# Chunked delta-rule recurrence: state products and intra-chunk output products separated, with the steps, banks and semaphores of that phase rearranged

A Trainium2 kernel in raw Bass, reviewed for correctness before it was run.

## The reference

~~~python
import math
import jax, jax.numpy as jnp
from jax import lax
import numpy as np
D_MODEL = 1024
BATCH = 1
SEQ = 256
DEPTH = 2
PLE_DIM = 256
FOX_HEADS = 8
FOX_HEAD_DIM = 64
FOX_WIDTH = FOX_HEADS * FOX_HEAD_DIM
Q_BLOCK = 128
POOL_WINDOWS = (2, 4, 8, 16)
POOL_GROUPS = 4
POOL_GROUP_DIM = 128
POOL_WIDTH = POOL_GROUPS * POOL_GROUP_DIM
GDN_HEADS = 4
GDN_HEAD_DIM = 128
GDN_WIDTH = GDN_HEADS * GDN_HEAD_DIM
GDN_CONV = 4
GDN_CHUNK = 64
N_BRANCHES = 3
IN_SPLITS = (3 * FOX_WIDTH, FOX_HEADS, POOL_WIDTH, 3 * GDN_WIDTH, GDN_HEADS, GDN_HEADS, GDN_WIDTH, N_BRANCHES * D_MODEL)
IN_WIDTH = sum(IN_SPLITS)
PEER_HEADS = 8
PEER_KEYS = 128
PEER_N_EXPERTS = PEER_KEYS * PEER_KEYS
PEER_QUERY_DIM = 256
PEER_HALF = PEER_QUERY_DIM // 2
PEER_TOPK = 16
PEER_TOKEN_BLOCK = 128
DEEPNORM_ALPHA = (2 * DEPTH) ** 0.25
DEEPNORM_BETA = (8 * DEPTH) ** -0.25
LN_EPS = 1e-5
RMS_EPS = 1e-6
L2_EPS = 1e-6
kernel_name = "hybrid_fox_pool_gdn_peer_deepnorm"
def layer_norm(x, g, b):
    xf = x.astype(jnp.float32)
    mu = jnp.mean(xf, axis=-1, keepdims=True)
    var = jnp.mean(jnp.square(xf - mu), axis=-1, keepdims=True)
    return ((xf - mu) * lax.rsqrt(var + LN_EPS) * g.astype(jnp.float32) + b.astype(jnp.float32)).astype(x.dtype)
def forgetting_attention(q, k, v, f_logit):
    B, S, H, Dh = q.shape
    nb = S // Q_BLOCK
    cum = jnp.cumsum(jax.nn.log_sigmoid(f_logit.astype(jnp.float32)), axis=1)
    cum_k = cum.transpose(0, 2, 1)[:, :, None, :]
    kpos = jnp.arange(S)
    scale = FOX_HEAD_DIM ** -0.5
    qb = q.reshape(B, nb, Q_BLOCK, H, Dh).transpose(1, 0, 2, 3, 4)
    cb = cum.reshape(B, nb, Q_BLOCK, H).transpose(1, 0, 3, 2)
    starts = jnp.arange(nb) * Q_BLOCK
    def block(args):
        qi, ci, start = args
        s = jnp.einsum('bqhd,bkhd->bhqk', qi, k).astype(jnp.float32) * scale
        s = s + ci[..., None] - cum_k
        qpos = start + jnp.arange(Q_BLOCK)
        causal = qpos[:, None] >= kpos[None, :]
        s = jnp.where(causal, s, -jnp.inf)
        pr = jax.nn.softmax(s, axis=-1).astype(v.dtype)
        return jnp.einsum('bhqk,bkhd->bqhd', pr, v)
    out = lax.map(block, (qb, cb, starts))
    return out.transpose(1, 0, 2, 3, 4).reshape(B, S, H * Dh)
def multiscale_pool(xp, w_pool, pool_scale):
    B, S, _ = xp.shape
    xg = xp.reshape(B, S, POOL_GROUPS, POOL_GROUP_DIM).astype(jnp.float32)
    cs = jnp.concatenate([jnp.zeros_like(xg[:, :1]), jnp.cumsum(xg, axis=1)], axis=1)
    t = jnp.arange(S)
    windows = jnp.array(POOL_WINDOWS, dtype=jnp.int32)
    lo = jnp.maximum(t[:, None] + 1 - windows[None, :], 0)
    grp = jnp.arange(POOL_GROUPS)[None, :]
    win_sum = cs[:, 1:] - cs[:, lo, grp, :]
    count = (t[:, None] + 1 - lo).astype(jnp.float32)
    pooled = win_sum / count[None, :, :, None] - xg
    mixed = jnp.einsum('bsgc,gcd->bsgd', pooled, w_pool.astype(jnp.float32))
    out = mixed.reshape(B, S, POOL_WIDTH) * pool_scale.astype(jnp.float32)
    return out.astype(xp.dtype)
def causal_depthwise_conv(x, w):
    C = x.shape[-1]
    return lax.conv_general_dilated(x, w.astype(x.dtype), window_strides=(1,), padding=[(GDN_CONV - 1, 0)],
                                    dimension_numbers=('NWC', 'WIO', 'NWC'), feature_group_count=C)
def l2norm(x):
    return x * lax.rsqrt(jnp.sum(x * x, axis=-1, keepdims=True) + L2_EPS)
def gated_delta_rule(q, k, v, g, beta):
    B, S, H, D = q.shape
    C = GDN_CHUNK
    n = S // C
    def chunks(a):
        a = a.reshape((B, n, C, H) + a.shape[3:])
        return jnp.moveaxis(a, 3, 1)
    q = chunks(q) * (D ** -0.5)
    k = chunks(k)
    v = chunks(v)
    g = jnp.cumsum(chunks(g), axis=-1)
    beta = chunks(beta)
    k_beta = k * beta[..., None]
    v_beta = v * beta[..., None]
    tri_strict = jnp.tril(jnp.ones((C, C), dtype=bool), -1)
    tri_incl = jnp.tril(jnp.ones((C, C), dtype=bool))
    def decay(mask):
        return jnp.exp(jnp.where(mask, g[..., :, None] - g[..., None, :], -jnp.inf))
    L = jnp.einsum('bhnid,bhnjd->bhnij', k_beta, k) * decay(tri_strict)
    eye = jnp.eye(C, dtype=jnp.float32)
    T = lax.linalg.triangular_solve(eye + L, jnp.broadcast_to(eye, L.shape), left_side=True, lower=True,
                                    unit_diagonal=True)
    u = T @ v_beta
    w = T @ (k_beta * jnp.exp(g)[..., None])
    a_intra = jnp.einsum('bhnid,bhnjd->bhnij', q, k) * decay(tri_incl)
    g_last = g[..., -1]
    def step(state, xs):
        q_c, k_c, u_c, w_c, a_c, g_c, gl = xs
        v_new = u_c - w_c @ state
        o = (q_c * jnp.exp(g_c)[..., None]) @ state + a_c @ v_new
        k_dec = k_c * jnp.exp(gl[..., None] - g_c)[..., None]
        state = state * jnp.exp(gl)[..., None, None] + jnp.einsum('bhcd,bhce->bhde', k_dec, v_new)
        return state, o
    xs = tuple(jnp.moveaxis(a, 2, 0) for a in (q, k, u, w, a_intra, g, g_last))
    s0 = jnp.zeros((B, H, D, D), dtype=jnp.float32)
    _, o = lax.scan(step, s0, xs)
    return o.transpose(1, 0, 3, 2, 4).reshape(B, S, H, D)
def gated_deltanet(qkv, b_logit, a_logit, z, conv_w, a_log, dt_bias, norm_g):
    B, S, _ = qkv.shape
    act = jax.nn.silu(causal_depthwise_conv(qkv, conv_w)).astype(jnp.float32)
    q, k, v = jnp.split(act, 3, axis=-1)
    q = l2norm(q.reshape(B, S, GDN_HEADS, GDN_HEAD_DIM))
    k = l2norm(k.reshape(B, S, GDN_HEADS, GDN_HEAD_DIM))
    v = v.reshape(B, S, GDN_HEADS, GDN_HEAD_DIM)
    beta = jax.nn.sigmoid(b_logit.astype(jnp.float32))
    g = -jnp.exp(a_log.astype(jnp.float32)) * jax.nn.softplus(a_logit.astype(jnp.float32) + dt_bias.astype(jnp.float32))
    o = gated_delta_rule(q, k, v, g, beta)
    o = o * lax.rsqrt(jnp.mean(o * o, axis=-1, keepdims=True) + RMS_EPS) * norm_g.astype(jnp.float32)
    o = o * jax.nn.silu(z.astype(jnp.float32).reshape(B, S, GDN_HEADS, GDN_HEAD_DIM))
    return o.reshape(B, S, GDN_WIDTH).astype(qkv.dtype)
def token_mixer(h, w_in, fox_fb, pool_w, pool_scale, gdn_conv, gdn_a_log, gdn_dt_bias, gdn_norm, w_branch, w_out):
    B, S, _ = h.shape
    proj = h @ w_in
    offsets = [int(o) for o in np.cumsum(IN_SPLITS)[:-1]]
    fox_qkv, fox_f, pool_in, gdn_qkv, gdn_b, gdn_a, gdn_z, gates = jnp.split(proj, offsets, axis=-1)
    fq, fk, fv = [t.reshape(B, S, FOX_HEADS, FOX_HEAD_DIM) for t in jnp.split(fox_qkv, 3, axis=-1)]
    branch_a = forgetting_attention(fq, fk, fv, fox_f + fox_fb)
    branch_b = multiscale_pool(pool_in, pool_w, pool_scale)
    branch_c = gated_deltanet(gdn_qkv, gdn_b, gdn_a, gdn_z, gdn_conv, gdn_a_log, gdn_dt_bias, gdn_norm)
    branches = jnp.stack([branch_a, branch_b, branch_c], axis=2)
    to_model = jnp.einsum('bsnw,nwd->bsnd', branches, w_branch)
    gate = jax.nn.sigmoid(gates.reshape(B, S, N_BRANCHES, D_MODEL))
    merged = jnp.sum(gate * to_model, axis=2)
    return merged @ w_out
def peer_ffn(h, w_q, sub_k1, sub_k2, u_tab, v_tab):
    B, S, D = h.shape
    q = (h @ w_q).reshape(B, S, PEER_HEADS, 2, PEER_HALF)
    s1 = jnp.einsum('bshd,hnd->bshn', q[..., 0, :], sub_k1).astype(jnp.float32)
    s2 = jnp.einsum('bshd,hnd->bshn', q[..., 1, :], sub_k2).astype(jnp.float32)
    v1, i1 = lax.top_k(s1, PEER_TOPK)
    v2, i2 = lax.top_k(s2, PEER_TOPK)
    cand_s = (v1[..., :, None] + v2[..., None, :]).reshape(B, S, PEER_HEADS, PEER_TOPK * PEER_TOPK)
    cand_i = (i1[..., :, None] * PEER_KEYS + i2[..., None, :]).reshape(B, S, PEER_HEADS, PEER_TOPK * PEER_TOPK)
    top_s, pos = lax.top_k(cand_s, PEER_TOPK)
    idx = jnp.take_along_axis(cand_i, pos, axis=-1)
    wts = jax.nn.softmax(top_s, axis=-1).astype(h.dtype)
    n_blk = (B * S) // PEER_TOKEN_BLOCK
    xt = h.reshape(n_blk, PEER_TOKEN_BLOCK, D)
    it = idx.reshape(n_blk, PEER_TOKEN_BLOCK, PEER_HEADS, PEER_TOPK)
    wt = wts.reshape(n_blk, PEER_TOKEN_BLOCK, PEER_HEADS, PEER_TOPK)
    def block(args):
        xb, ib, wb = args
        u_sel = u_tab[ib]
        act = jax.nn.gelu(jnp.einsum('thkd,td->thk', u_sel, xb), approximate=False)
        return jnp.einsum('thk,thkd->td', act * wb, v_tab[ib])
    out = lax.map(block, (xt, it, wt))
    return out.reshape(B, S, D)
def setup_inputs(seed: int = 0) -> dict:
    key = jax.random.key(seed)
    ks = jax.random.split(key, 26)
    f32 = jnp.float32
    nrm = lambda k, shape, s: jax.random.normal(k, shape, f32) * s
    dt = jnp.exp(jax.random.uniform(ks[9], (DEPTH, GDN_HEADS), f32, math.log(1e-3), math.log(1e-1)))
    return {
        "x": nrm(ks[0], (BATCH, SEQ, D_MODEL), 1.0),
        "p": nrm(ks[1], (DEPTH, BATCH, SEQ, PLE_DIM), 1.0),
        "w_in": nrm(ks[2], (DEPTH, D_MODEL, IN_WIDTH), D_MODEL ** -0.5),
        "fox_fb": 3.0 + nrm(ks[3], (DEPTH, FOX_HEADS), 0.5),
        "pool_w": nrm(ks[4], (DEPTH, POOL_GROUPS, POOL_GROUP_DIM, POOL_GROUP_DIM), POOL_GROUP_DIM ** -0.5),
        "pool_scale": 1.0 + nrm(ks[5], (DEPTH, POOL_WIDTH), 0.1),
        "gdn_conv": nrm(ks[6], (DEPTH, GDN_CONV, 1, 3 * GDN_WIDTH), GDN_CONV ** -0.5),
        "gdn_a_log": jnp.log(jax.random.uniform(ks[7], (DEPTH, GDN_HEADS), f32, 1.0, 16.0)),
        "gdn_dt_bias": dt + jnp.log(-jnp.expm1(-dt)),
        "gdn_norm": 1.0 + nrm(ks[8], (DEPTH, GDN_HEAD_DIM), 0.05),
        "w_branch": nrm(ks[10], (DEPTH, N_BRANCHES, FOX_WIDTH, D_MODEL), FOX_WIDTH ** -0.5),
        "w_out": nrm(ks[11], (DEPTH, D_MODEL, D_MODEL), D_MODEL ** -0.5 * DEEPNORM_BETA),
        "ln1_g": 1.0 + nrm(ks[12], (DEPTH, D_MODEL), 0.05),
        "ln1_b": nrm(ks[13], (DEPTH, D_MODEL), 0.02),
        "peer_wq": nrm(ks[14], (DEPTH, D_MODEL, PEER_HEADS * PEER_QUERY_DIM), D_MODEL ** -0.5),
        "peer_k1": nrm(ks[15], (DEPTH, PEER_HEADS, PEER_KEYS, PEER_HALF), PEER_HALF ** -0.5),
        "peer_k2": nrm(ks[16], (DEPTH, PEER_HEADS, PEER_KEYS, PEER_HALF), PEER_HALF ** -0.5),
        "peer_u": nrm(ks[17], (DEPTH, PEER_N_EXPERTS, D_MODEL), D_MODEL ** -0.5),
        "peer_v": nrm(ks[18], (DEPTH, PEER_N_EXPERTS, D_MODEL), DEEPNORM_BETA),
        "ple_gate": nrm(ks[19], (DEPTH, D_MODEL, D_MODEL), D_MODEL ** -0.5),
        "ple_proj": nrm(ks[20], (DEPTH, PLE_DIM, D_MODEL), PLE_DIM ** -0.5 * DEEPNORM_BETA),
        "ln2_g": 1.0 + nrm(ks[21], (DEPTH, D_MODEL), 0.05),
        "ln2_b": nrm(ks[22], (DEPTH, D_MODEL), 0.02),
    }
def reference(x, p, w_in, fox_fb, pool_w, pool_scale, gdn_conv, gdn_a_log, gdn_dt_bias, gdn_norm, w_branch, w_out,
              ln1_g, ln1_b, peer_wq, peer_k1, peer_k2, peer_u, peer_v, ple_gate, ple_proj, ln2_g, ln2_b):
    h = x
    for i in range(DEPTH):
        mix = token_mixer(h, w_in[i], fox_fb[i], pool_w[i], pool_scale[i], gdn_conv[i], gdn_a_log[i],
                          gdn_dt_bias[i], gdn_norm[i], w_branch[i], w_out[i])
        h = layer_norm(DEEPNORM_ALPHA * h + mix, ln1_g[i], ln1_b[i])
        ffn = peer_ffn(h, peer_wq[i], peer_k1[i], peer_k2[i], peer_u[i], peer_v[i])
        ple = jax.nn.sigmoid(h @ ple_gate[i]) * (p[i] @ ple_proj[i])
        h = layer_norm(DEEPNORM_ALPHA * h + ffn + ple, ln2_g[i], ln2_b[i])
    return h
_drawn_inputs = setup_inputs
def setup_inputs(seed=0):
    import zlib
    import numpy as np
    out = dict(_drawn_inputs(seed))
    spreads = {}
    factors = {}
    for name, (base, spread) in spreads.items():
        noise = np.random.default_rng([zlib.crc32(name.encode()), seed]).standard_normal(out[name].shape)
        drawn = base * np.exp(spread * noise) if base else spread * noise
        out[name] = __import__('jax').numpy.asarray(drawn.astype(out[name].dtype))
    for name, factor in factors.items():
        out[name] = (out[name] * factor).astype(out[name].dtype)
    return out
~~~

## The kernel before

This version passed the check below.

Parts that the change does not touch are left out, as marked.

~~~python
import itertools
from contextlib import ExitStack
import numpy as np
import concourse.bass as bass
from concourse import mybir
F32 = mybir.dt.float32
F32R = mybir.dt.float32r
U32 = mybir.dt.uint32
ALU = mybir.AluOpType
ACT = mybir.ActivationFunctionType
AX_X = mybir.AxisListType.X
P = 128
D = 1024
KT = D // P
T = 256
NB = T // P
DEPTH = 2
PLE = 256
FH, FD = 8, 64
GH, GD = 4, 128
CHUNK = 64
WINDOWS = (2, 4, 8, 16)
CONV = 4
BW = 512
EH, KEYS, TOPK = 8, 128, 16
NE = KEYS * KEYS
ALPHA = (2 * DEPTH) ** 0.25
LN_EPS, RMS_EPS, L2_EPS = 1e-5, 1e-6, 1e-6
MASKED = -1e30
LEVELS = 6
LEAD_RUNS = ((0, 2, 0, 8), (2, 6, 0, 2))
REST_RUNS = ((0, 1, 8, 8), (2, 2, 2, 3), (4, 1, 2, 1), (8, 8, 0, 1))
NLEAD = sum(n * w for _, n, _, w in LEAD_RUNS)
NCAND = NLEAD + sum(n * w for _, n, _, w in REST_RUNS)
PIECE = 1024
RAWS, HIS = 7, 6
C_ID, C_TRI, C_ONES, C_BTRI, C_AFTER, C_ZERO, C_CMASK = (i * P for i in range(7))
C_DMASK = 7 * P + 32
C_CID = C_DMASK + CHUNK
C_LEV = C_CID + CHUNK
C_BAND = C_LEV + LEVELS * CHUNK
C_IOTA = C_BAND + 3 * 4 * P
C_SIGN = C_IOTA + 64
NCONST = C_SIGN + 48
Q_CONV, Q_PSC, Q_NORM = 0, 48, 52
Q_BIAS, Q_ALOG = 56, 72
Q_WS = 80
Q_PW = Q_WS + KT * 16
Q_PT = Q_PW + 512
NPARAM = Q_PT + 2 * T
RING = 8
RANKS = EH * TOPK
AHEAD = 2
SELECT_LINKS = 27
HALF = TOPK // 2
ROW_LINKS = TOPK
def steps():
# ... lines 58 to 73 left out
    halves = [("wide", i, j, b) for i in range(3) for j in range(4) for b in range(2)][3:]
    def gated(n):
        out = []
        for step in [halves.pop(0) for _ in range(n)]:
            out += [step] + ([("wide_out", step[1], step[3])] if step[2] == 3 and step[1] < 2 else [])
        return out
    def attend(k):
        out = [("shares", *divmod(k - 1, 4))] if 1 <= k < 9 else []
        out += [("fo", *divmod(k - 3, 4))] if k >= 3 else []
        out += [("pt", *divmod(k - 2, 4))] if 2 <= k < 10 else []
        return out + (fs(*divmod(k, 4)) if k < 8 else [])
    def exponentials(k):
        return [("exps", *divmod(k, 4))] if k < 8 else []
    for lev in range(1, LEVELS):
        s += [("y", lev, b) for b in range(2)] + attend(lev - 1) + gated(1) + exponentials(lev - 1)
        s += ([("ty", lev), ("uy", lev)] if lev < LEVELS - 1 else [("uy", lev, b) for b in range(2)]) + gated(2)
    s += [("uv", 0), ("uv", 1), ("wT", 0), ("wT", 1)] + attend(5)
    for n in range(4):
        b, c = n // 2, n % 2
        s += [("vn", b, c)] + exponentials(5 + n) + gated(1) + [("o", b, c)]
        s += [("dS", b, c)] + attend(6 + n) + (gated(1) if n < 2 else attend(9)) if n < 3 else attend(10)
    assert not halves
    s += [("late",), ("wide_out", 2, 0), ("wide_out", 2, 1), ("onorm", 0), ("onorm", 1)]
    for group in gate(1) + br(0) + br(1) + [gate(2)[0], [("oT", 0), ("oT", 1)], gate(2)[1]]:
        s += group
    s += br(2)[0] + [("br", 2, 1, 0), ("mT", 0, 0), ("mT", 1, 0), ("br", 2, 1, 1), ("mT", 0, 1)]
    s += [("outa", 0), ("mT", 1, 1), ("outa", 1)]
    s += [("out", 0, 0), ("out", 0, 1), ("out", 1, 0), ("stats", 0), ("ln1", 0), ("out", 1, 1)]
    s += [("h1T", 0, 0), ("h1T", 0, 1), ("stats", 1), ("ln1", 1), ("wq0", 0), ("sc", 0, 0)]
    s += [("h1T", 1, 0), ("h1T", 1, 1), ("select", 0), ("wq0", 1), ("sc", 1, 0), ("texp", 0)]
# ... lines 104 to 118 left out
NO_BANK = {"outa", "wide", "wide_out", "late", "o", "shares", "exps", "softplus", "onorm", "stats", "ln1", "ln2", "select", "texp", "wqh", "pgw", "row", "experts"}
STEPS = steps()
def rows_later(kinds, rows):
    out, held = [], []
    first = STEPS.index(("wqh", 1, 0))
# ... lines 124 to 134 left out
def first_products(L):
    turns = [[("hT", b, q) for q in range(2)] for b in range(2)]
    def products(b, js):
        return [("poolw", b, j) for j in js]
    if L:
# ... lines 140 to 145 left out
PE_STEPS = [first_products(L) for L in range(DEPTH)]
ACT_STEPS = rows_later(("wq", "sc", "pp", "pg"), 1)
DVE_STEPS = rows_later(("pg",), 2)
FILLS = [s for s in STEPS if s[0] not in NO_BANK]
NBANK = 6
# ... lines 151 to 179 left out
GROUPS = group_list()
GROUP_OF = {step: i for i, g in enumerate(GROUPS) for step in g[0]}
PIECES = [(i, j) for i, g in enumerate(GROUPS) for j in range(len(g[2]))]
SPLIT_PIECES = [(i, j) for i, j in PIECES if GROUPS[i][1]]
QUERY_PIECES = [[(GROUP_OF[("wq", hd // 2, hd % 2) if hd else ("wq0", 0)], j) for j in range(2)] for hd in range(EH)]
KEY_PIECES = [(GROUP_OF["sc", 0, 1], j) for j in range(2)]
PROJECTION_PIECES = [(GROUP_OF["pp", 0, 0], j) for j in range(2)]
EXTRAS = QUERY_PIECES[4] + QUERY_PIECES[5] + PROJECTION_PIECES
EXTRAS += QUERY_PIECES[3] + QUERY_PIECES[6] + QUERY_PIECES[7] + QUERY_PIECES[1] + QUERY_PIECES[2] + QUERY_PIECES[0] + KEY_PIECES
RING_PIECES = [piece for piece in PIECES if piece not in EXTRAS]
COUNTED = [(i, j) for i, j in RING_PIECES if GROUPS[i][2][j] is None]
# ... lines 191 to 206 left out
SPLIT_AT = dense_splits(False)
LO_SPLIT_AT = dense_splits(True)
def build(nc, x, weights, params, lnrows, consts, experts, cum_rows, out):
    with ExitStack() as ctx:
        def sb(name, cols, dt=F32):
            return ctx.enter_context(nc.sbuf_tensor(name, [P, cols], dt))
        def sem(name):
            return ctx.enter_context(nc.semaphore(name))
# ... lines 215 to 218 left out
        def two_ways(name, cols):
            with nc.sbuf_tensor(name + "_r", [P, cols], F32R) as rounded:
# ... lines 221 to 264 left out
        DT = at(5120, 512).rearrange("p (b n) -> p b n", b=2)
# ... lines 266 to 304 left out
        psum = ctx.enter_context(nc.psum_tensor("psum", [P, NBANK, 512], F32))
        acc = ctx.enter_context(nc.psum_tensor("acc", [P, D], F32))
# ... lines 307 to 318 left out
        def band(kind, g):
            return cst[:, C_BAND + (4 * kind + g) * P:][:, 0:P]
        def heads(ap, n=GH):
            return ap.rearrange("p (h d) -> p h d", h=n)
        def over(ap, n):
# ... lines 324 to 335 left out
        bank_drained = [sem(f"bank_drained{i}") for i in range(NBANK)]
        dve_step, act_step = sem("dve_step"), sem("act_step")
        sp_neg, sp_exp, sp_one, sp_ln, logs_ready = (sem(n) for n in ("sp_neg", "sp_exp", "sp_one", "sp_ln", "logs_ready"))
        ecum_ready, dt_ready, conv_ready, silu_ready = (sem(n) for n in ("ecum_ready", "dt_ready", "conv_ready", "silu_ready"))
        sq_ready, ss_ready, rs_ready = (sem(n) for n in ("sq_ready", "ss_ready", "rs_ready"))
        u_init, x1_ready, x_ready = (sem(n) for n in ("u_init", "x1_ready", "x_ready"))
        fmax_ready, fexp_ready = sem("fmax_ready"), sem("fexp_ready")
        cum_out, ckeys_in, cdiag_in, cmask_added = (sem(n) for n in ("cum_out", "ckeys_in", "cdiag_in", "cmask_added"))
        shares_ready = sem("shares_ready")
        vnew_ready, o_filled, o_ready = (sem(n) for n in ("vnew_ready", "o_filled", "o_ready"))
        oss_ready, ors_ready, on_ready = (sem(n) for n in ("oss_ready", "ors_ready", "on_ready"))
        merged_ready, var_ready, rstd_ready = (sem(n) for n in ("merged_ready", "var_ready", "rstd_ready"))
        h1_half, h1_ready, h2_ready = sem("h1_half"), sem("h1_ready"), sem("h2_ready")
        top_ready, texp_ready, idx_ready, wts_ready = (sem(n) for n in ("top_ready", "texp_ready", "idx_ready", "wts_ready"))
        slot_in = [sem(f"slot_in{i}") for i in range(RING)]
        wide_filled, wide_drained, late_ready = (sem(n) for n in ("wide_filled", "wide_drained", "late_ready"))
        idx_staged, wts_staged = sem("idx_staged"), sem("wts_staged")
        dot_ready, dot_used, diag_ready, row_used = (sem(n) for n in ("dot_ready", "dot_used", "diag_ready", "row_used"))
        acc_filled, acc_drained, base_ready = sem("acc_filled"), sem("acc_drained"), sem("base_ready")
# ... lines 355 to 357 left out
        def place(L, step):
            n = L * len(FILLS) + FILLS.index(step)
            return n % NBANK, n // NBANK
        def bank(L, step):
            return psum[:, place(L, step)[0], :]
        def filled(L, step):
            b, use = place(L, step)
            return bank_filled[b], use + 1
# ... lines 366 to 370 left out
        def landed(L, n):
            return slot_in[n % RING], 16 * (L * NB * RANKS // RING + n // RING + 1)
        def new_values(L, n):
            return (vnew_ready, 3 * L + n) if n else drained(L, ("uv", 0))
        def half_rows(c):
            return slice(c * CHUNK, (c + 1) * CHUNK)
        def loaded(L, piece):
# ... lines 378 to 427 left out
        POOL_LO = [(0, 1), (0, 3)]
        def first_group(L):
            return [(L, (0, j)) for j in range(len(GROUPS[0][2]))] if L < DEPTH else []
        HI_STEPS = [st for st in FILLS if st[0] in ("hT", "mT", "poolmix", "fo", "oT")]
# ... lines 432 to 557 left out
        def _(pe):
# ... lines 559 to 622 left out
            def turn(L, b, q):
                bk, use = place(L, ("hT", b, q))
                if use:
                    pe.wait_ge(bank_drained[bk], use)
                if L:
                    pe.wait_ge(h2_ready, (L - 1) * NB + b + 1)
                else:
                    pe.wait_ge(x_in[b], 16)
                for j in range(4):
                    last = tp(psum[:, bk, j * P:(j + 1) * P], h[:, b, (4 * q + j) * P:(4 * q + j + 1) * P], ident)
                last.then_inc(bank_filled[bk], 1)
            ends = [None, None]
            def across(L, banks, left, right, swap, width=CHUNK):
                for hd in range(GH):
                    cs = slice(hd * CHUNK, (hd + 1) * CHUNK)
                    for b in range(2):
                        for c in range(2):
                            rows, made = half_rows(c), half_rows(1 - c if swap[b] else c)
                            at_b = b * T if width == CHUNK else 0
                            to = slice(at_b + hd * width, at_b + (hd + 1) * width)
                            yield mm(bank(L, banks[b])[made, to], left[rows, b, cs], right(rows, b, cs), start=True, stop=True)
            def chunk_inverse(L, step):
                kind = step[0]
                level = 0 if kind in ("t0", "uv") else step[1]
                made = [step, ("uy", level)] if kind == "ty" else [step[:-1] + (b,) for b in range(2)]
                for st in made:
                    bk, use = place(L, st)
                    if use:
                        pe.wait_ge(bank_drained[bk], use)
                if kind == "t0":
                    pe.wait_ge(*dense_consts(L))
                    pe.wait_ge(u_init, L * NB + NB)
                elif kind == "y" and level == 1:
                    pe.wait_ge(x1_ready, L * NB + NB)
                    for b in range(2):
                        pe.wait_ge(*drained(L, ("t0", b)))
                elif kind == "y":
                    pe.wait_ge(x_ready, (L * (LEVELS - 2) + level - 1) * NB)
                    pe.wait_ge(*drained(L, ("ty", level - 1)))
                elif kind == "uv":
                    for b in range(2):
                        pe.wait_ge(*drained(L, ("uy", LEVELS - 1, b)))
                else:
                    for b in range(2):
                        pe.wait_ge(*drained(L, ("y", level, b)))
                    if level > 1:
                        pe.wait_ge(*drained(L, ("uy", level - 1)))
                if kind == "t0":
                    products = across(L, made, Um, lambda rows, b, cs: cident[rows, :], (0, 1))
                elif kind == "y":
                    products = across(L, made, Xm, lambda rows, b, cs: Tm[rows, b, cs], (0, 1))
                elif kind == "uv":
                    products = across(L, made, Um, lambda rows, b, cs: vb[rows, b, 2 * cs.start:2 * cs.stop], (0, 1), P)
                elif kind == "uy":
                    products = across(L, made, Ym, lambda rows, b, cs: Um[rows, b, cs], (0, 1))
                else:
                    t_products = across(L, [step] * 2, Um, lambda rows, b, cs: Ym[rows, b, cs], (0, 0))
                    u_products = across(L, made[1:] * 2, Ym, lambda rows, b, cs: Um[rows, b, cs], (1, 1))
                    products = itertools.chain.from_iterable(zip(t_products, u_products))
                products = list(products)
                ends[0], ends[1] = products[-2 if kind == "ty" else -3], products[-1]
                ends[0].then_inc(bank_filled[place(L, step)[0]], 1)
            for L in range(DEPTH):
                for step in PE_STEPS[L]:
# ... lines 687 to 690 left out
                    if kind == "poolw":
                        _, b, j = step
                        bk, use = place(L, ("pool", b))
                        if j == 0:
                            if use:
                                pe.wait_ge(bank_drained[bk], use)
                            for q in range(2):
                                pe.wait_ge(*drained(L, ("hT", b, q)))
                        token_major(L, GROUP_OF["pool", b], [j], hT, [(psum[:, bk, :], b)], KT, False, 0)
                        if j == 3:
                            ends[b].then_inc(bank_filled[bk], 1)
                        elif b:
                            read(L, GROUP_OF["pool", b], j, ends[b])
# ... lines 704 to 745 left out
                    if kind == "wqh":
                        bk, use = place(L, ("wq",) + step[1:])
                        pe.wait_ge(bank_drained[bk], use)
                        query_half(L, GROUP_OF[("wq",) + step[1:]], psum[:, bk, :], 0)
                        continue
                    if kind == "pgw":
                        _, c, j = step
                        blocks = []
                        for b in range(2):
                            bk, use = place(L, ("pg", c, b))
                            if j == 0:
                                pe.wait_ge(bank_drained[bk], use)
                            blocks.append((psum[:, bk, :], b))
                        embedding_piece(L, GROUP_OF["pg", c, 0], j, blocks)
                        if j == 3:
                            for b in range(2):
                                ends[b].then_inc(bank_filled[place(L, ("pg", c, b))[0]], 1)
                        continue
                    if kind == "wide":
# ... lines 765 to 771 left out
                    if kind == "outa":
                        j = step[1]
                        halves = []
                        for b in range(NB):
                            bk, use = place(L, ("out", 0, b))
                            pe.wait_ge(bank_drained[bk], use)
                            pe.wait_ge(*drained(L, ("mT", b, 0)))
                            halves.append((psum[:, bk, :], b))
                        token_major(L, GROUP_OF["out", 0, 0], [j], hT, halves, KT, False, 0)
                        read(L, GROUP_OF["out", 0, 0], j, ends[1])
                        continue
                    if kind == "o":
                        _, b, c = step
                        n = 2 * b + c
                        rows = slice(c * CHUNK, (c + 1) * CHUNK)
                        pe.wait_ge(*new_values(L, n))
                        for hd in range(GH):
                            cs, own = slice(hd * P, (hd + 1) * P), slice(hd * CHUNK, (hd + 1) * CHUNK)
                            last = mm(bank(L, ("vn", b, c))[CHUNK:P, cs], att[rows, b, own], vnew[rows, b, cs], start=not n, stop=True, skip_group_check=True)
                        last.then_inc(o_filled, 1)
                        continue
                    if kind in ("t0", "y", "ty", "uy", "uv"):
                        if step[-1] == 1 and kind != "ty" or kind == "uy" and step[1] < LEVELS - 1:
                            ends[1].then_inc(bank_filled[place(L, step)[0]], 1)
                        else:
                            chunk_inverse(L, step)
                        continue
                    if kind in NO_BANK:
                        continue
                    bk, use = place(L, step)
                    ps = psum[:, bk, :]
# ... lines 803 to 806 left out
                    if both and step[-1]:
                        ends[1].then_inc(bank_filled[bk], 1)
                        continue
                    if use:
                        pe.wait_ge(bank_drained[bk], use)
                    if both:
                        other = step[:-1] + (1,)
# ... lines 814 to 895 left out
                    elif kind == "wT":
                        for b in range(2):
                            pe.wait_ge(*drained(L, ("uy", LEVELS - 1, b)))
                        for b in range(2):
                            for hd in range(GH):
                                cs = slice(hd * CHUNK, (hd + 1) * CHUNK)
                                for ps2, c in blocks:
                                    rows = half_rows(c)
                                    ends[c] = mm(ps2[:, b * T + hd * CHUNK:b * T + (hd + 1) * CHUNK], kbe[rows, b, hd * P:(hd + 1) * P], Um[rows, b, cs], start=True, stop=True)
                    elif kind == "vn":
                        _, b, c = step
                        n = 2 * b + c
                        rows = slice(c * CHUNK, (c + 1) * CHUNK)
                        pe.wait_ge(*drained(L, ("wT", c)))
                        if n == 0:
                            pe.sem_inc(bank_filled[bk], 1)
                            continue
                        pe.wait_ge(*drained(L, ("dS", (n - 1) // 2, (n - 1) % 2)))
                        for hd in range(GH):
                            cs = slice(hd * P, (hd + 1) * P)
                            t0 = (2 * hd + c) * P
                            last = mm(ps[:, cs], pairs[:, b, t0:t0 + P], Sm[:, n % 2, cs], start=hd == 0, stop=False, skip_group_check=True)
                    elif kind == "dS":
                        _, b, c = step
                        rows = slice(c * CHUNK, (c + 1) * CHUNK)
                        pe.wait_ge(*new_values(L, 2 * b + c))
                        for hd in range(GH):
                            cs = slice(hd * P, (hd + 1) * P)
                            last = mm(ps[:, cs], kdec[rows, b, cs], vnew[rows, b, cs], start=True, stop=True)
                    elif kind == "oT":
                        b = step[1]
# ... lines 927 to 985 left out
                    if both:
                        last = ends[0]
                    last.then_inc(bank_filled[bk], 1)
        @block.scalar
        def _(act):
            AC = nc.scalar.activation
# ... lines 992 to 1016 left out
            def columns_hi(L, b, q):
                hi, _ = split_target(("hT", b, q))
                act.wait_ge(*filled(L, ("hT", b, q)))
                AC(hi, bank(L, ("hT", b, q)).rearrange("p (k t) -> p k t", k=4), ACT.Copy).then_inc(act_hi_ready, 1)
            act.sem_inc(dot_used, TOPK)
            for L in range(DEPTH):
                for step in ACT_STEPS:
# ... lines 1024 to 1066 left out
                        n = L * 4 + (step[1] if kind == "ln1" else 2 + step[1]) + 1
                        act.wait_ge(var_ready, n)
                        inv_sqrt(rstd[:, :], mv[:, 1:2], mv[:, 1:2], rstd_ready)
                        if step == ("ln2", 1):
                            for piece in first_group(L + 1)[2:]:
                                split_hi(*piece)
                        continue
                    if kind == "o":
                        _, b, c = step
                        rows = slice(c * CHUNK, (c + 1) * CHUNK)
                        act.wait_ge(o_filled, 4 * L + 2 * b + c + 1)
                        made = bank(L, ("vn", b, c))[CHUNK:P, :]
                        AC(om[rows, b, :], made, ACT.Copy).then_inc(o_ready, 1)
                        act.wait_ge(o_ready, 4 * L + 2 * b + c + 1)
                        act.sem_inc(drained(L, ("vn", b, c))[0], 1)
                        continue
                    if kind == "exps":
                        _, b, hp = step
                        act.wait_ge(fmax_ready, L * 8 + b * 4 + hp + 1)
                        for j in range(2):
                            hd = 2 * hp + j
                            e = fE[:, hp % 2, j, 0:(b + 1) * P]
                            AC(e, e, ACT.Exp, bias=fmax[:, b, hd:hd + 1], accum_out=fsum[:, b, hd:hd + 1]).then_inc(fexp_ready, 1)
                        continue
# ... lines 1091 to 1155 left out
                    if step == ("t4", 0, 0):
                        for b in range(NB):
                            act.wait_ge(*drained(L, ("gbc", b)))
                            AC(DT[:, b, :], DT[:, b, :], ACT.Exp).then_inc(dt_ready, 1)
                            AC(egl[:, b, :], glast[:, b, :], ACT.Exp).then_inc(dt_ready, 1)
                    ps = bank(L, step)
                    bk, use = place(L, step)
                    done = bank_drained[bk]
                    if kind in ("small", "lt", "at", "ty", "uy", "dS", "br", "out") or step == ("h1T", 0, 1):
                        continue
                    if kind == "cum":
                        b = step[1]
                        act.wait_ge(*drained(L, step))
                        AC(ecum[:, b, :], cpos[:, b, :], ACT.Exp).then_inc(ecum_ready, 1)
                        continue
                    if kind in ("gbc", "vn"):
                        continue
                    if kind == "tr":
                        _, k3, b = step
                        if k3 < 2:
                            n = L * 4 + b * 2 + k3 + 1
                            act.wait_ge(*filled(L, step))
                            if n > 1:
                                act.wait_ge(ss_ready, n - 1)
                            if step == ("tr", 0, 0):
# ... lines 1181 to 1185 left out
                    if kind == "fs":
                        continue
                    act.wait_ge(*filled(L, step))
                    if step in HI_STEPS:
                        hi, _ = split_target(step)
# ... lines 1191 to 1271 left out
        def _(dve):
            TT, TS, STT, CP = nc.vector.tensor_tensor, nc.vector.tensor_scalar, nc.vector.scalar_tensor_tensor, nc.vector.tensor_copy
# ... lines 1274 to 1362 left out
            def split_lo(L, piece):
                n, s = split_number(L, piece), raw_slot(L, piece)
                dve.wait_ge(w_hi_ready, n + 1)
                TT(w_lo[:, s, :], raw[:, s, :], w_hi[:, n % HIS, :].bitcast(F32), ALU.subtract).then_inc(w_lo_ready, 1)
            def columns_lo(L, b, q):
                step = ("hT", b, q)
                hi, lo = split_target(step)
                dve.wait_ge(act_hi_ready, hi_count(L, step))
                TT(lo, bank(L, step).rearrange("p (k t) -> p k t", k=4), hi.bitcast(F32), ALU.subtract).then_inc(bank_drained[place(L, step)[0]], 1)
            dve.sem_inc(diag_ready, 1)
            for L in range(DEPTH):
                for step in DVE_STEPS:
                    kind = step[0]
                    for piece in LO_SPLIT_AT.get(step, ()):
                        split_lo(L, piece)
                    if kind == "hT":
                        if L == 0 or step[1]:
                            columns_lo(L, *step[1:])
                        continue
# ... lines 1382 to 1402 left out
                        dve.wait_ge(sp_ln, L + 1)
                        link(TT(spz, spl, spz, ALU.add))
                        link(TT(spd, spd, spz, ALU.mult))
                        link(STT(logs, spy, 0.0, spd, ALU.max, ALU.add))
                        STT(logs[:, :, 8:12], logs[:, :, 8:12], -1.0, each(aexp[:, :], 2), ALU.mult, ALU.mult).then_inc(logs_ready, 1)
                        continue
                    if kind == "onorm":
                        b = step[1]
                        o = heads(om[:, b, :])
                        dve.wait_ge(o_ready, 4 * L + 2 * b + 2)
                        link(TT(heads(osq), o, o, ALU.mult))
                        link(nc.vector.tensor_reduce(oss[:, b, :], heads(osq), AX_X, ALU.add))
                        TS(oss[:, b, :], oss[:, b, :], 1.0 / GD, RMS_EPS, ALU.mult, ALU.add).then_inc(oss_ready, 1)
                        dve.wait_ge(ors_ready, L * NB + b + 1)
                        link(TT(o, o, over(ors[:, b, :], GD), ALU.mult))
                        dve.wait_ge(late_ready, 2 * L + 1)
                        TT(o, o, heads(zs[:, b, :]), ALU.mult).then_inc(on_ready, 1)
                        continue
                    if kind == "shares":
# ... lines 1422 to 1553 left out
                    elif step == ("h1T", 0, 1):
                        dve.wait_ge(*filled(L, step))
                        CP(h1w[:, 4:8, 0:P], ps.rearrange("p (k t) -> p k t", k=4)).then_inc(done, 1)
                    elif kind == "small":
                        dve.wait_ge(*filled(L, step))
                        TT(sm[:, step[1], :], ps[:, 0:16], par[:, Q_BIAS:Q_BIAS + 16], ALU.add).then_inc(done, 1)
                    elif kind == "cum":
                        b = step[1]
                        dve.wait_ge(*filled(L, step))
                        TS(cneg[:, b, :], ps[:, 0:12], -1.0, None, ALU.mult)
                        CP(cpos[:, b, :], ps[:, 8:16]).then_inc(done, 1)
                    elif kind == "gbc":
                        b = step[1]
                        dve.wait_ge(*drained(L, ("cum", b)))
                        dve.wait_ge(*filled(L, step))
                        dve.wait_ge(*dense_consts(L))
                        CP(glast[:, b, :].rearrange("p (h c) -> p c h", h=4), ps[:, T:T + 8].rearrange("p (c h) -> p c h", c=2))
                        for hd in range(GH):
                            cs = slice(hd * CHUNK, (hd + 1) * CHUNK)
                            last = STT(DT[:, b, cs], ps[:, cs], cneg[:, b, 8 + hd:9 + hd], dmask, ALU.add, ALU.add)
                        last.then_inc(done, 1)
                    elif kind == "tr":
                        _, k3, b = step
                        if k3 < 2:
# ... lines 1578 to 1582 left out
                            if k3 == 0:
                                dve.wait_ge(ecum_ready, L * NB + b + 1)
                                if b:
                                    dve.wait_ge(*filled(L, ("t4", 3, 0)))
                            dve.wait_ge(rs_ready, n)
                            if k3 == 0:
# ... lines 1589 to 1596 left out
                        else:
                            dve.wait_ge(*filled(L, step))
                            outs = ((vb[:, b, :], beta[:, b, :]),)
                        for dst, scale in outs:
                            last = TT(heads(dst), heads(ps), over(scale, GD), ALU.mult)
                        last.then_inc(done, 1)
                    elif kind == "lt":
                        b = step[1]
                        dve.wait_ge(*dense_consts(L))
                        dve.wait_ge(dt_ready, 2 * (L * NB + b + 1))
                        dve.wait_ge(*filled(L, step))
                        TT(lt[:, b, :], ps[:, 0:T], DT[:, b, :], ALU.mult).then_inc(done, 1)
                        dve.wait_ge(*drained(L, step))
                        link(TT(heads(Um[:, b, :]), heads(lt[:, b, :]), each(lev(0), GH), ALU.mult))
                        TT(heads(Xm[:, b, :]), heads(lt[:, b, :]), each(lev(1), GH), ALU.mult).then_inc(x1_ready, 1)
                        TT(heads(Um[:, b, :]), heads(Um[:, b, :]), each(cident, GH), ALU.add).then_inc(u_init, 1)
                    elif kind == "at":
                        b = step[1]
                        dve.wait_ge(*filled(L, step))
                        TT(att[:, b, :], ps[:, 0:T], DT[:, b, :], ALU.mult).then_inc(done, 1)
                    elif kind in ("ty", "uy"):
                        dve.wait_ge(*filled(L, step))
                        made = ps.rearrange("p (b n) -> p b n", b=2)
                        if kind == "ty":
                            last = TT(Tm, Tm, made, ALU.add)
                        elif step == ("uy", LEVELS - 1, 0):
                            last = TT(Um[:, 0, :], Um[:, 0, :], made[:, 0, :], ALU.add)
                        else:
                            bs = slice(1 if step[1] == LEVELS - 1 else 0, 2)
                            for c in range(2):
                                rows = half_rows(c)
                                last = TT(Um[rows, bs, :], Um[rows, bs, :], made[half_rows(1 - c), bs, :], ALU.add)
                        last.then_inc(done, 1)
                    elif kind == "vn":
                        _, b, c = step
                        if b + c:
                            rows = half_rows(c)
                            dve.wait_ge(*drained(L, ("uv", b)))
                            dve.wait_ge(*filled(L, step))
                            TT(vnew[rows, b, :], vnew[rows, b, :], ps[0:CHUNK, :], ALU.add).then_inc(vnew_ready, 1)
                    elif kind == "dS":
                        _, b, c = step
                        n = 2 * b + c
                        dve.wait_ge(*filled(L, step))
                        if n == 0:
                            last = CP(Sm[:, 1, :], ps)
                        else:
                            for hd in range(GH):
                                cs = slice(hd * P, (hd + 1) * P)
                                last = STT(Sm[:, (n + 1) % 2, cs], Sm[:, n % 2, cs], egl[:, b, 2 * hd + c:2 * hd + c + 1], ps[:, cs], ALU.mult, ALU.add)
                        last.then_inc(done, 1)
                    elif kind == "fs":
                        _, b, hp, j = step
                        w = (b + 1) * P
                        hd = 2 * hp + j
                        if j == 0 and hp == 0:
                            dve.wait_ge(cmask_added, 2 * L + b + 1)
                        dve.wait_ge(*filled(L, step))
                        if j == 0 and hp >= 2:
                            dve.wait_ge(*filled(L, ("pt", b, hp - 2)))
                        elif j == 0 and b:
                            dve.wait_ge(*filled(L, ("pt", 0, hp + 2)))
                        STT(fE[:, hp % 2, j, 0:w], ps[:, 0:w], cneg[:, b, hd:hd + 1], ckeys[:, hd, :] if b else cdiag[:, hd, :], ALU.add, ALU.add).then_inc(done, 1)
                        if j:
                            dve.wait_ge(*drained(L, ("fs", b, hp, 0)))
                            dve.wait_ge(*drained(L, step))
                            nc.vector.tensor_reduce(fmax[:, b, 2 * hp:2 * hp + 2], fE[:, hp % 2, :, 0:w], AX_X, ALU.max, negate=True).then_inc(fmax_ready, 1)
                    elif kind == "br":
                        _, n, c, b = step
                        cs = slice(c * 512, (c + 1) * 512)
                        g = gate_of(n, c, b)
                        dve.wait_ge(*filled(L, step))
                        if n:
                            dve.wait_ge(*drained(L, ("gate", n, c, b)))
                        else:
                            dve.wait_ge(*((wide_drained, NB * (3 * L + 2) + b + 1) if c else (late_ready, 2 * L + 2)))
                        if n == 0:
                            TT(merged[:, b, cs], ps, g, ALU.mult).then_inc(done, 1)
                        else:
                            TT(g, ps, g, ALU.mult).then_inc(done, 1)
                            dve.wait_ge(*drained(L, step))
                            last = TT(merged[:, b, cs], merged[:, b, cs], g, ALU.add)
# ... lines 1679 to 1682 left out
                    elif kind == "out":
                        _, c, b = step
                        cs = slice(c * 512, (c + 1) * 512)
                        dve.wait_ge(*filled(L, step))
                        STT(rr[:, b, cs], h[:, b, cs], ALPHA, ps, ALU.mult, ALU.add).then_inc(done, 1)
                        if c == 0:
                            dve.wait_ge(*drained(L, step))
# ... lines 1690 to 1699 left out
def constants():
# ... lines 1701 to 1708 left out
    c[:, C_CMASK:C_CMASK + P] = np.where(t <= r, 0, MASKED)
    def own(m):
        return np.where(r < CHUNK, m[:, :CHUNK], m[:, CHUNK:])
    c[:, C_DMASK:C_DMASK + CHUNK] = own(np.where((t >= r) & same, 0, MASKED))
# ... lines 1713 to 1728 left out
def kernel(x, p, w_in, fox_fb, pool_w, pool_scale, gdn_conv, gdn_a_log, gdn_dt_bias, gdn_norm, w_branch, w_out,
# ... lines 1730 to 1790 left out
    args = [nc.dram_tensor(n + "_dram", a.shape, F32, kind="ExternalInput").ap() for n, a in arrays.items()]
    cum_rows = nc.dram_tensor("cum_dram", (DEPTH, FH, T), F32, kind="Internal").ap()
    out = nc.dram_tensor("out_dram", (T, D), F32, kind="ExternalOutput").ap()
# ... lines 1794 to 1797 left out
~~~

## The change

The within-chunk output product `att @ vnew` is taken out of the serial chunk recurrence. It is done once for all four chunks, after the last `vnew`, as a new bank step `ov` that uses the same quadrant-tiled `across` pattern as `uv`. Each `vn` step becomes one closed group of matmuls: the vector engine adds its lower half into `vnew`, and the scalar engine copies its upper half into `om`. Chunk 0 has no incoming state, so its `vn` and `o` steps disappear. The wide gate products and exponentials are spread again over the shorter chain.

~~~diff
--- before.py
+++ after.py
@@ -87,12 +87,12 @@
     for lev in range(1, LEVELS):
         s += [("y", lev, b) for b in range(2)] + attend(lev - 1) + gated(1) + exponentials(lev - 1)
         s += ([("ty", lev), ("uy", lev)] if lev < LEVELS - 1 else [("uy", lev, b) for b in range(2)]) + gated(2)
     s += [("uv", 0), ("uv", 1), ("wT", 0), ("wT", 1)] + attend(5)
-    for n in range(4):
-        b, c = n // 2, n % 2
-        s += [("vn", b, c)] + exponentials(5 + n) + gated(1) + [("o", b, c)]
-        s += [("dS", b, c)] + attend(6 + n) + (gated(1) if n < 2 else attend(9)) if n < 3 else attend(10)
+    s += gated(1) + exponentials(5) + [("dS", 0, 0)] + attend(6) + gated(1)
+    s += [("vn", 0, 1)] + gated(1) + exponentials(6) + [("o", 0, 1), ("dS", 0, 1)] + attend(7)
+    s += [("vn", 1, 0)] + gated(1) + exponentials(7) + [("o", 1, 0), ("dS", 1, 0)] + attend(8) + gated(1) + attend(9)
+    s += [("vn", 1, 1)] + gated(1) + [("o", 1, 1)] + attend(10) + [("ov", 0), ("ov", 1)]
     assert not halves
     s += [("late",), ("wide_out", 2, 0), ("wide_out", 2, 1), ("onorm", 0), ("onorm", 1)]
     for group in gate(1) + br(0) + br(1) + [gate(2)[0], [("oT", 0), ("oT", 1)], gate(2)[1]]:
         s += group
@@ -341,9 +341,9 @@
         u_init, x1_ready, x_ready = (sem(n) for n in ("u_init", "x1_ready", "x_ready"))
         fmax_ready, fexp_ready = sem("fmax_ready"), sem("fexp_ready")
         cum_out, ckeys_in, cdiag_in, cmask_added = (sem(n) for n in ("cum_out", "ckeys_in", "cdiag_in", "cmask_added"))
         shares_ready = sem("shares_ready")
-        vnew_ready, o_filled, o_ready = (sem(n) for n in ("vnew_ready", "o_filled", "o_ready"))
+        vnew_ready, o_ready = sem("vnew_ready"), sem("o_ready")
         oss_ready, ors_ready, on_ready = (sem(n) for n in ("oss_ready", "ors_ready", "on_ready"))
         merged_ready, var_ready, rstd_ready = (sem(n) for n in ("merged_ready", "var_ready", "rstd_ready"))
         h1_half, h1_ready, h2_ready = sem("h1_half"), sem("h1_ready"), sem("h2_ready")
         top_ready, texp_ready, idx_ready, wts_ready = (sem(n) for n in ("top_ready", "texp_ready", "idx_ready", "wts_ready"))
@@ -642,9 +642,9 @@
                             to = slice(at_b + hd * width, at_b + (hd + 1) * width)
                             yield mm(bank(L, banks[b])[made, to], left[rows, b, cs], right(rows, b, cs), start=True, stop=True)
             def chunk_inverse(L, step):
                 kind = step[0]
-                level = 0 if kind in ("t0", "uv") else step[1]
+                level = 0 if kind in ("t0", "uv", "ov") else step[1]
                 made = [step, ("uy", level)] if kind == "ty" else [step[:-1] + (b,) for b in range(2)]
                 for st in made:
                     bk, use = place(L, st)
                     if use:
@@ -661,8 +661,10 @@
                     pe.wait_ge(*drained(L, ("ty", level - 1)))
                 elif kind == "uv":
                     for b in range(2):
                         pe.wait_ge(*drained(L, ("uy", LEVELS - 1, b)))
+                elif kind == "ov":
+                    pe.wait_ge(*new_values(L, 3))
                 else:
                     for b in range(2):
                         pe.wait_ge(*drained(L, ("y", level, b)))
                     if level > 1:
@@ -672,8 +674,10 @@
                 elif kind == "y":
                     products = across(L, made, Xm, lambda rows, b, cs: Tm[rows, b, cs], (0, 1))
                 elif kind == "uv":
                     products = across(L, made, Um, lambda rows, b, cs: vb[rows, b, 2 * cs.start:2 * cs.stop], (0, 1), P)
+                elif kind == "ov":
+                    products = across(L, made, att, lambda rows, b, cs: vnew[rows, b, 2 * cs.start:2 * cs.stop], (0, 1), P)
                 elif kind == "uy":
                     products = across(L, made, Ym, lambda rows, b, cs: Um[rows, b, cs], (0, 1))
                 else:
                     t_products = across(L, [step] * 2, Um, lambda rows, b, cs: Ym[rows, b, cs], (0, 0))
@@ -779,19 +783,9 @@
                             halves.append((psum[:, bk, :], b))
                         token_major(L, GROUP_OF["out", 0, 0], [j], hT, halves, KT, False, 0)
                         read(L, GROUP_OF["out", 0, 0], j, ends[1])
                         continue
-                    if kind == "o":
-                        _, b, c = step
-                        n = 2 * b + c
-                        rows = slice(c * CHUNK, (c + 1) * CHUNK)
-                        pe.wait_ge(*new_values(L, n))
-                        for hd in range(GH):
-                            cs, own = slice(hd * P, (hd + 1) * P), slice(hd * CHUNK, (hd + 1) * CHUNK)
-                            last = mm(bank(L, ("vn", b, c))[CHUNK:P, cs], att[rows, b, own], vnew[rows, b, cs], start=not n, stop=True, skip_group_check=True)
-                        last.then_inc(o_filled, 1)
-                        continue
-                    if kind in ("t0", "y", "ty", "uy", "uv"):
+                    if kind in ("t0", "y", "ty", "uy", "uv", "ov"):
                         if step[-1] == 1 and kind != "ty" or kind == "uy" and step[1] < LEVELS - 1:
                             ends[1].then_inc(bank_filled[place(L, step)[0]], 1)
                         else:
                             chunk_inverse(L, step)
@@ -905,17 +899,15 @@
                     elif kind == "vn":
                         _, b, c = step
                         n = 2 * b + c
                         rows = slice(c * CHUNK, (c + 1) * CHUNK)
-                        pe.wait_ge(*drained(L, ("wT", c)))
-                        if n == 0:
-                            pe.sem_inc(bank_filled[bk], 1)
-                            continue
+                        for at_c in range(2):
+                            pe.wait_ge(*drained(L, ("wT", at_c)))
                         pe.wait_ge(*drained(L, ("dS", (n - 1) // 2, (n - 1) % 2)))
                         for hd in range(GH):
                             cs = slice(hd * P, (hd + 1) * P)
                             t0 = (2 * hd + c) * P
-                            last = mm(ps[:, cs], pairs[:, b, t0:t0 + P], Sm[:, n % 2, cs], start=hd == 0, stop=False, skip_group_check=True)
+                            last = mm(ps[:, cs], pairs[:, b, t0:t0 + P], Sm[:, n % 2, cs], start=True, stop=True)
                     elif kind == "dS":
                         _, b, c = step
                         rows = slice(c * CHUNK, (c + 1) * CHUNK)
                         pe.wait_ge(*new_values(L, 2 * b + c))
@@ -1072,14 +1064,10 @@
                                 split_hi(*piece)
                         continue
                     if kind == "o":
                         _, b, c = step
-                        rows = slice(c * CHUNK, (c + 1) * CHUNK)
-                        act.wait_ge(o_filled, 4 * L + 2 * b + c + 1)
-                        made = bank(L, ("vn", b, c))[CHUNK:P, :]
-                        AC(om[rows, b, :], made, ACT.Copy).then_inc(o_ready, 1)
-                        act.wait_ge(o_ready, 4 * L + 2 * b + c + 1)
-                        act.sem_inc(drained(L, ("vn", b, c))[0], 1)
+                        act.wait_ge(*filled(L, ("vn", b, c)))
+                        AC(om[half_rows(c), b, :], bank(L, ("vn", b, c))[CHUNK:P, :], ACT.Copy).then_inc(o_ready, 1)
                         continue
                     if kind == "exps":
                         _, b, hp = step
                         act.wait_ge(fmax_ready, L * 8 + b * 4 + hp + 1)
@@ -1167,9 +1155,9 @@
                         b = step[1]
                         act.wait_ge(*drained(L, step))
                         AC(ecum[:, b, :], cpos[:, b, :], ACT.Exp).then_inc(ecum_ready, 1)
                         continue
-                    if kind in ("gbc", "vn"):
+                    if kind in ("gbc", "vn", "ov"):
                         continue
                     if kind == "tr":
                         _, k3, b = step
                         if k3 < 2:
@@ -1368,8 +1356,12 @@
                 step = ("hT", b, q)
                 hi, lo = split_target(step)
                 dve.wait_ge(act_hi_ready, hi_count(L, step))
                 TT(lo, bank(L, step).rearrange("p (k t) -> p k t", k=4), hi.bitcast(F32), ALU.subtract).then_inc(bank_drained[place(L, step)[0]], 1)
+            def read_both(L, b, c):
+                dve.wait_ge(*new_values(L, 2 * b + c))
+                dve.wait_ge(o_ready, 3 * L + 2 * b + c)
+                dve.sem_inc(drained(L, ("vn", b, c))[0], 1)
             dve.sem_inc(diag_ready, 1)
             for L in range(DEPTH):
                 for step in DVE_STEPS:
                     kind = step[0]
@@ -1408,9 +1400,9 @@
                         continue
                     if kind == "onorm":
                         b = step[1]
                         o = heads(om[:, b, :])
-                        dve.wait_ge(o_ready, 4 * L + 2 * b + 2)
+                        dve.wait_ge(*drained(L, ("ov", b)))
                         link(TT(heads(osq), o, o, ALU.mult))
                         link(nc.vector.tensor_reduce(oss[:, b, :], heads(osq), AX_X, ALU.add))
                         TS(oss[:, b, :], oss[:, b, :], 1.0 / GD, RMS_EPS, ALU.mult, ALU.add).then_inc(oss_ready, 1)
                         dve.wait_ge(ors_ready, L * NB + b + 1)
@@ -1628,16 +1620,27 @@
                                 last = TT(Um[rows, bs, :], Um[rows, bs, :], made[half_rows(1 - c), bs, :], ALU.add)
                         last.then_inc(done, 1)
                     elif kind == "vn":
                         _, b, c = step
-                        if b + c:
-                            rows = half_rows(c)
-                            dve.wait_ge(*drained(L, ("uv", b)))
-                            dve.wait_ge(*filled(L, step))
-                            TT(vnew[rows, b, :], vnew[rows, b, :], ps[0:CHUNK, :], ALU.add).then_inc(vnew_ready, 1)
+                        rows = half_rows(c)
+                        dve.wait_ge(*drained(L, ("uv", b)))
+                        dve.wait_ge(*filled(L, step))
+                        TT(vnew[rows, b, :], vnew[rows, b, :], ps[0:CHUNK, :], ALU.add).then_inc(vnew_ready, 1)
+                        if b + c == 2:
+                            read_both(L, b, c)
+                    elif kind == "ov":
+                        b = step[1]
+                        dve.wait_ge(o_ready, 3 * L + 2 * b + 1)
+                        dve.wait_ge(*filled(L, step))
+                        for c in range(2):
+                            rows, made = half_rows(c), ps[half_rows(1 - c if b else c), :]
+                            last = TT(om[rows, b, :], om[rows, b, :], made, ALU.add) if b + c else CP(om[rows, b, :], made)
+                        last.then_inc(done, 1)
                     elif kind == "dS":
                         _, b, c = step
                         n = 2 * b + c
+                        if n:
+                            read_both(L, b, c)
                         dve.wait_ge(*filled(L, step))
                         if n == 0:
                             last = CP(Sm[:, 1, :], ps)
                         else:
~~~

## The check

The check is the build for the chip, then a run in the instruction-level simulator with its race detector on. The run must end, and the outputs must be finite and agree with the reference within bounds. The ways it can end:

A. it passes
B. a data race: two accesses to the same memory (SBUF, PSUM or DRAM) that nothing orders, a PSUM bank conflict among them
C. a semaphore race: a wait that different increments can meet, or an increment or clear that is not ordered with a wait and can change what the wait sees
D. deadlock or hang: instructions wait on each other for ever, whether the build finds the cycle, the simulator stops, or the run times out
E. NaN or inf turns up in an output or on the way
F. wrong values: finite, but they differ from the reference by more than the check allows
G. a read of memory that was never written or still holds another tile's data, or an access out of bounds
H. the build refuses the kernel: no space, an operand or instruction that the hardware rules do not allow, or a check of the builder such as low-precision accumulation
I. the chip stops the program with an error

## The review, before the run

**Step list.** The old loop took `gated(1)` six times: four beside `vn`, two after `dS`. The new lines also take six, so `assert not halves` holds. The halves left are wide(2,1,0) to wide(2,3,1), so no `wide_out` falls in this stretch. Exponentials 5, 6, 7 and attend 5 to 10 each appear once. Each `exps` still follows the `fs` that feeds it and precedes the `shares` that needs it.

**Banks.** `FILLS` loses ("vn",0,0) and gains two `ov`. Numbering stays consecutive, so distances elsewhere are unchanged. Assuming two `fs` steps per pair, counting from uv0 = 0 gives dS00 8, vn01 13, dS01 14, vn10 19, dS10 20, vn11 25, fo13 26, ov0 27, ov1 28.
- vn10 reuses vn01's bank, drained at the vector engine's dS01 step.
- vn11 reuses vn10's bank, drained at dS10.
- The bank of vn11 goes to a later gate fill and is drained inside vn11 itself.
- ov0 and ov1 follow fo11 and pt12.

Each fill has exactly one drain.

**Counts per layer.**
- `vnew_ready` rises three times, as before.
- `o_ready` now rises three times. `read_both` waits for `3 * L + 2 * b + c`, which is 3L+1, 3L+2, 3L+3. `ov` waits for 3L+1 (b=0) and 3L+3 (b=1), which cover the `om` rows it adds to.
- The drain by `dve.sem_inc` comes after both the vector add and the scalar copy have completed.

**Cycles.** At dS01 and dS10 the vector engine waits for the `o` just before it in the list. At vn11 it waits for a later step, o11. The scalar engine needs only `filled(vn11)` for that copy. The wide half between them has no `wide_out`. The vector add has already been issued, so PE's `new_values(L, 3)` can be met. No cycle is visible. A weight split scheduled between vn11 and o11 would matter only if it needed later vector work, such as a low split.

**PE.**
- `vn` now waits for both `wT` banks.
- Each `hd` is its own start/stop group on separate columns, as in `dS`, so clearing bits loses no partial sum.
- For `ov`, `products[-3]` is the last product of b=0 and `products[-1]` that of b=1, so the fill increments are right.
- The swap (0,1) puts b=1, c in rows `half_rows(1 - c)`, and the drain reads those rows.
- Widths match `uv`: 64 `att` columns against 128 `vnew` columns per head. The whole bank is written.

**om.** Chunk 0 is a `CP`; the other three are adds onto the scalar copy after `o_ready`. All 128 rows of both blocks are written. `onorm` waits on the drain of `ov`. Next-layer writes follow PE's `oT` through `filled(vn)`.

**State.** The Sm slots alternate 1, 0, 1 and are read by vn01, vn10, vn11, ordered by the `dS` drains. `vnew` and `att` are next overwritten only after later PE fills.

**PSUM sharing.** The scalar engine reads partitions 64–127 of a `vn` bank while the vector engine may read 0–63. The Trainium skill's PSUM page gives the collision unit as bank by 32-partition quadrant, and different quadrants ran clean. This is safe unless the detector works by whole bank.

**Numerics.** An fp32 PSUM accumulation becomes an fp32 vector add, which makes no material difference.

**Least trusted.** `o_filled` also ordered the scalar engine after every PE read of `att` and `vnew`. Now `late` and `wide_out(2, b)` can run before `ov`. This is a race if their targets, or a prefetch keyed to the fill or the drain of vn11, share arena space with `att` or `vnew`. The gate's other half (c=0) seems to be written much earlier, during the inverse, which suggests separate storage. Those allocations are not shown.

Chances: A 0.70, B 0.14, C 0.02, D 0.05, E 0.01, F 0.04, G 0.01, H 0.03, I 0.00.

Forecast: A.

## The result

The version passed the check. It also gave the right result on a Trainium2 chip.

## Which parts matter

Each of these was run through the same check:

- the change without its part at lines 1412 to 1640 (from `dve.wait_ge(o_ready, 4 * L + 2 * b + 2)`) of the kernel before: deadlocked ("DeadlockException: Deadlock detected! / simulate(): machine quiescent with 19 timeline(s) still parked — deadlock: /   core 0 I-12706: parked on SemWait { wait: SyncWait { sync_type: semaphore, id: 144, ant_name: Some("bank_filled2"), wait_mode: sem_ge_imm, wait_value: Some(18), wait_reg: None }, receive_overhead_ns: 7 }")

## Why

The risky part is who releases the `vn` banks. The old scalar step released each one with `act.sem_inc(drained(L, ("vn", b, c))[0], 1)`, and the change deletes that line. Its replacement is on the vector engine:

- `read_both` runs at dS01 for vn01, at dS10 for vn10 and inside vn11 for vn11.
- The `b + c == 2` test and the `if n:` test together give each of the three fills exactly one release.

The run with a part left out shows how much rests on the vector engine's part. It keeps the new PE and scalar code and the definition of `read_both`, but drops the vector changes at `onorm`, `vn`, `ov` and `dS`, so nobody releases a `vn` bank and `ov` loses its branch and drain. It deadlocked.

In code order, by the review's numbering, vn01 is fill 13 and vn10 is fill 19 on the same bank. PE reaches vn10 and needs vn01's release through `pe.wait_ge(bank_drained[bk], use)`. Later in the data flow, the vector engine's vn10 step waits for PE's fill of that bank. PE waits for a release that no instruction makes, and the vector engine waits for PE.

The quoted wait is on `bank_filled2` for 18, which is a wait for a fill, so it fits this. The tool text does not name the step, and 18 other timelines are not printed. That run also kept `onorm`'s old wait, `4 * L + 2 * b + 2`. With b=1 in layer 0 it asks for 4, while `o_ready` now rises only to 3. Either defect would stop the kernel.

**The release is not early.** `dve.sem_inc` is not attached to the add. The Trainium skill's PSUM page warns that an increment made by the sequencer alone is no completion signal. `read_both` therefore first waits on `new_values(L, 2 * b + c)`, which the add raises on completion, and on `o_ready` at `3 * L + 2 * b + c`, which the scalar copy raises. Without the `o_ready` wait, nothing shown keeps PE from refilling the bank under the scalar copy (not run). For the add there is a second guard: PE waits on the same `new_values` itself, at dS01, dS10 and `ov`, before it refills the bank.

**Counts.** Scalar copies run for chunks 01, 10 and 11, so `o_ready` gains three per layer. The waits 3L+1, 3L+2 and 3L+3 match. `ov` uses 3L+1 for b=0 and 3L+3 for b=1. A leftover factor of 4 would hang or wait on the wrong copy (not run).

**om.** Chunk 0 has no scalar copy, so its rows must be written, not added to. `if b + c else CP(om[rows, b, :], made)` does that. An add there would take unwritten or stale data (not run). `onorm` then waits on `drained(L, ("ov", b))`, so it sees the finished sum.

**ov layout.** PE places b=1 with swapped halves through `(0, 1)`, and the vector engine reads `half_rows(1 - c if b else c)`. The two agree. A mismatch would exchange two chunks and give finite wrong values (not run).

**vn accumulation.** The old `start=hd == 0, stop=False` left the group open for the `o` product to continue. With that product moved to another bank, each head is complete with `start=True, stop=True` on its own columns.

**wT.** The removed vn00 waited for `wT` 0, as vn10 did itself. The new loop waits for both.

Two things are not settled by the evidence. The arena placement of `att`, `vnew` and the late gate tiles is not printed; the pass says no race was found, not why. Each smaller piece of the vector change was also not run alone.

## On a chip

This version also gave the right result on a Trainium2 chip, which bears on a point that a simulator pass leaves open: the scalar engine may read partitions 64–127 of a `vn` bank while the vector engine reads 0–63. The Trainium skill's PSUM page says that different quadrants of one bank ran clean, which supports it. Nothing shown says whether the two reads really overlapped in that run.

## The review in hindsight

The forecast of A was right. The step that decided it was following the deleted scalar release to its replacements: "Each fill has exactly one drain", with vn01 at dS01, vn10 at dS10 and vn11 inside its own step. The run without the vector part deadlocked, which fits this, though that run also lacked the `ov` drain and kept `onorm`'s old count. The `o_ready` recount to three per layer was also done with numbers.

The review was right to check the vn11 case, where the vector engine waits for a scalar step that comes later in the list, and it closed that case by the scalar engine needing only the fill.

Two doubts proved harmless in the check. One was that the detector might judge a collision by whole bank. The other was that the lost `o_filled` ordering might let `late` or `wide_out` overtake reads of `att` and `vnew`. The second depends on allocations that are left out, so listing it as least trusted was fair.

One small gap is real. The review says the `sem_inc` "comes after both the vector add and the scalar copy have completed", but does not say that the vector engine's wait on its own `vnew_ready` is what puts the standalone increment after the add. Nor does it say that PE waits for the same value itself before it refills the bank.

## What to carry to other kernels

When a change moves the release of a bank to another engine, list every fill and find its one release in the new code; the run with the vector part left out, releases included, deadlocked. When a producer step is dropped, recompute every wait on its semaphore, per layer and per trip, and look for ordering that the dropped step carried for others. For a release made by a standalone semaphore increment, check that a wait or an explicit drain that covers each reader's completion comes before the next write, the issuing engine's own reads included.
